# A change to a kernel

A Trainium2 kernel in raw Bass. Each change is traced through the code before it is run; then its result is given, and at the end why.

## The inputs

From the reference program:

~~~python
D_MODEL = 2048
BATCH = 1
SEQ = 256
DEPTH = 1
D_MIX = D_MODEL
SB_HEAD_DIM = 64
SB_WIDTH = D_MIX // 4
SB_HEADS = SB_WIDTH // SB_HEAD_DIM
SSM_WIDTH = D_MIX // 4
SSM_GROUP_CH = 16
SSM_GROUPS = SSM_WIDTH // SSM_GROUP_CH
SSM_STATE = 64
DIFF_WIDTH = D_MIX - SB_WIDTH - SSM_WIDTH
DIFF_HEAD_DIM = 64
DIFF_V_DIM = 2 * DIFF_HEAD_DIM
DIFF_HEADS = DIFF_WIDTH // DIFF_V_DIM
IN_COLS = 3 * SB_WIDTH + SSM_WIDTH + 3 * DIFF_WIDTH
N_GROUPS = 4
EXPERTS_PER_GROUP = 8
N_EXPERTS = N_GROUPS * EXPERTS_PER_GROUP
TOP_K_IN_GROUP = 2
D_EXPERT = D_MODEL // 4
Q_BLOCK = 128
EPS = 1e-6
kernel_name = 'hybrid_sb_s5_diffattn_hmoe'
~~~

The reference program's inputs, by name, type and shape:

~~~text
x: float32 [1, 256, 2048]
norm_mix_g: float32 [1, 2048]
w_in: float32 [1, 2048, 5120]
sb_norm_g: float32 [1, 512]
ssm_lam_re: float32 [1, 32, 64]
ssm_lam_im: float32 [1, 32, 64]
ssm_b_re: float32 [1, 32, 64, 16]
ssm_b_im: float32 [1, 32, 64, 16]
ssm_c_re: float32 [1, 32, 16, 64]
ssm_c_im: float32 [1, 32, 16, 64]
ssm_d: float32 [1, 32, 16]
ssm_log_dt: float32 [1, 32]
ssm_w_glu: float32 [1, 512, 512]
ssm_b_glu: float32 [1, 512]
ssm_norm_g: float32 [1, 512]
diff_lq1: float32 [1, 64]
diff_lk1: float32 [1, 64]
diff_lq2: float32 [1, 64]
diff_lk2: float32 [1, 64]
diff_subln_g: float32 [1, 128]
w_out: float32 [1, 2048, 2048]
norm_ffn_g: float32 [1, 2048]
router_group_w: float32 [1, 2048, 4]
router_group_b: float32 [1, 4]
router_expert_w: float32 [1, 4, 2048, 8]
router_expert_b: float32 [1, 4, 8]
expert_w1: float32 [1, 32, 2048, 512]
expert_w3: float32 [1, 32, 2048, 512]
expert_w2: float32 [1, 32, 512, 2048]
final_norm_g: float32 [2048]
~~~

## The kernel

This version passes the check below. Parts that the changes do not touch are left out, as marked.

~~~python
import concourse.bass as bass
from concourse import mybir
from contextlib import ExitStack
import math
D = 2048
T = 256
P = 128
TB = T // P
DC = D // P
SBW = D // 4
SBH = SBW // 64
SSW = D // 4
SG, SN, SC = SSW // 16, 64, 16
ST = SG * SN // P
DFH = (D - SBW - SSW) // 128
IN_COLS = 3 * SBW + SSW + 3 * (D - SBW - SSW)
NG, EPG = 4, 8
NE = NG * EPG
DE = D // 4
EC = DE // P
EPS = 1e-6
LAM_INIT = 0.8 - 0.6 * math.exp(-0.3 * 0)
QSCALE = 64 ** -0.5
NEG = -1e30
UW = 4096
SLOTS_A = 4
SLOTS_B = 6
SLOT = 64
QE = P // SLOT
ITERS = NE // QE
PASSES = T // SLOT
EXTRA = 8
BLOCKS = ([("u", 0, 3 * SBW)] + [("sbq", 0, 0), ("sbk", 0, SBW), ("sbv", 0, 2 * SBW)]
          + [(k, i, 3 * SBW + SSW + o * (D - SBW - SSW) + 512 * i)
             for i in range(2) for o, k in enumerate(("dfq", "dfk", "dfv"))])
NB = len(BLOCKS)
OUT_UNITS = [(0, 0), (1, 0), (0, 1), (1, 1), (2, 0), (2, 1), (3, 0), (3, 1)]
UNITS_A = 2 * NB + len(OUT_UNITS)
def build(nc, x, norm_mix_g, w_in, sb_norm_g, lam_re, lam_im, b_re, b_im, c_re, c_im, ssm_d, log_dt,
          w_glu, b_glu, ssm_norm_g, lq1, lk1, lq2, lk2, subln_g, w_out, norm_ffn_g,
          rg_w, rg_b, re_w, re_b, e_w1, e_w3, e_w2, final_g, out):
    F = mybir.dt.float32
    BF = mybir.dt.bfloat16
    I32 = mybir.dt.int32
    ALU = mybir.AluOpType
    ACT = mybir.ActivationFunctionType
    AX = mybir.AxisListType.X
    ds = bass.ds
    ctx = ExitStack()
    with ctx:
        def sb(name, shape, dt=F):
            return ctx.enter_context(nc.sbuf_tensor(name, shape, dt))
        def sem(name):
            return ctx.enter_context(nc.semaphore(name))
# ... lines 55 to 59 left out
        reg_s = sb("reg_s", [P, 4096])
        reg_d = sb("reg_d", [P, 8192])
        def slot(s):
            return ring4[:, s * UW:(s + 1) * UW] if s < SLOTS_A else reg_e[:, (s - SLOTS_A) * UW:(s - SLOTS_A + 1) * UW]
        def slot_of(j):
            return (j + SLOTS_A) % SLOTS_B
        def used(n_, k):
            return n_ * 6 + SLOTS_B + k
        def unit(s):
            return slot(s).rearrange("p (c n) -> p c n", n=512)
        def unit2(s):
            return slot(s).rearrange("p (c n) -> p c n", n=D)
        def v3(ap, b):
            return ap.rearrange("p (a b) -> p a b", b=b)
        xt = v3(reg_x[:, :], D)
        xnT = v3(reg_t[:, :], T)
# ... lines 76 to 125 left out
        g_mix, g_ffn = pcol[:, 0:16], pcol[:, 16:32]
# ... lines 127 to 137 left out
        rmsc = sb("rmsc", [P, 16])
# ... lines 139 to 141 left out
        psb = [ctx.enter_context(nc.psum_tensor(f"ps{i}", [P, 512], F)) for i in range(8)]
        pj, at = psb[0:4], psb[4:8]
# ... lines 144 to 160 left out
        vchain = sem("vchain")
        achain = sem("achain")
# ... lines 163 to 165 left out
        tr_done = sem("tr_done")
        tr_evac = sem("tr_evac")
# ... lines 168 to 214 left out
        lam_exp = sem("lam_exp")
        h_add = sem("h_add")
        h_sq = sem("h_sq")
        h_rs = sem("h_rs")
        hn_s = sem("hn_s")
        h_hi = sem("h_hi")
        h_r1 = sem("h_r1")
        h_mid = sem("h_mid")
        h_lo = sem("h_lo")
        rt_done = sem("rt_done")
        rt_sel = sem("rt_sel")
        rt_m = sem("rt_m")
        rt_e = sem("rt_e")
        rk_done = sem("rk_done")
        rk_ready = sem("rk_ready")
        e_sel = sem("e_sel")
        e_selw = sem("e_selw")
        e_gath = sem("e_gath")
        e_gev = sem("e_gev")
# ... lines 234 to 238 left out
        e_silu = sem("e_silu")
        e_h = sem("e_h")
# ... lines 241 to 248 left out
        hi = reg_y[:, 0:2048].bitcast(BF).rearrange("p (b d) -> p b d", d=D)
        mid = reg_y[:, 2048:4096].bitcast(BF).rearrange("p (b d) -> p b d", d=D)
        lo = reg_s[:, 0:2048].bitcast(BF).rearrange("p (b d) -> p b d", d=D)
# ... lines 252 to 269 left out
        r_gm, r_m1, r_m2, r_mx, r_gs, r_dn, r_w1, r_w2 = (r_(2 * i, 1) for i in range(8))
        r_tp, r_el, r_e1, r_e2, r_s8, r_g8, r_t8 = (r_(16 + 16 * i, EPG) for i in range(7))
        r_goh, r_xg, r_ex, r_desc = r_(128, NG), r_(136, 5), r_(146, 5), rtmp[:, 156:164]
        r_big = rtmp[:, 164:228].rearrange("p (b k e) -> p b k e", b=2, e=EPG)
        xeT = v3(reg_t[:, 0:2048], P)
        a1 = reg_t[:, 2048:2560]
        a3 = reg_t[:, 2560:3072]
        hs = reg_t[:, 3072:3328]
        hT = v3(reg_t[:, 3328:3584], SLOT)
        gT = reg_t[:, 3584:3840]
        selS = reg_t[:, 3840:3968].bitcast(BF).rearrange("p (b q s) -> p b q s", b=2, q=QE)
        selW = reg_s[:, 3840:4096].rearrange("p (b q s) -> p b q s", b=2, q=QE)
        hn = v3(reg_d[:, 0:4096], D)
        hr1 = v3(reg_d[:, 4096:8192], D)
        ye = reg_d[:, 4096:6144]
        fg = reg_d[:, 0:2048]
        junk = (reg_d[:, 2048:4096], reg_d[:, 6144:8192])
        fin = dfc[:, 0, 0:8]
        w_in_u = w_in.rearrange("l (c p) n -> p (l c) n", p=P)
        w_out_u = w_out.rearrange("l (c p) n -> p (l c) n", p=P)
        x_v = x.rearrange("o (b p) d -> p (o b) d", p=P)
        out_v = out.rearrange("o (b p) d -> p (o b) d", p=P)
        w1_v = e_w1.rearrange("l e (h c p) n -> p (l e) h c n", h=2, p=P)
        w3_v = e_w3.rearrange("l e (h c p) n -> p (l e) h c n", h=2, p=P)
        w2_v = e_w2.rearrange("l e (h c p) n -> p (l e) h c n", h=2, p=P)
        @block.sync
        def _(sp):
            for b in range(TB):
                sp.dma_start(xt[:, b, :], x_v[:, b, :]).then_inc(x_in[b], 16)
            sp.dma_start(spar[:, 0, :], lam_re.rearrange("l (j h) n -> (l j) (h n)", h=2)).then_inc(lam_in, 16)
            sp.dma_start(spar[:, 1, :], lam_im.rearrange("l (j h) n -> (l j) (h n)", h=2)).then_inc(lam_in, 16)
# ... lines 301 to 307 left out
            def later_parameters():
# ... lines 309 to 314 left out
                for k in range(NG):
                    sp.dma_start(rw[:, :, NG + EPG * k:NG + EPG * (k + 1)],
                                 re_w[:, k].rearrange("l (c p) e -> p (l c) e", p=P)).then_inc(rw_in, 16)
                sp.dma_start(rw[:, :, 0:NG], rg_w.rearrange("l (c p) e -> p (l c) e", p=P)).then_inc(rw_in, 16)
                sp.dma_start(rbias[:, 0:NG], rg_b.broadcast_to([P, NG])).then_inc(rw_in, 16)
                sp.dma_start(rbias[:, NG:], re_b.rearrange("l g e -> l (g e)").broadcast_to([P, NE])).then_inc(rw_in, 16)
            for n in range(UNITS_A):
                s = n % SLOTS_A
# ... lines 323 to 333 left out
                if n == 12:
                    sp.wait_ge(bu_done, ST)
                    for b in range(TB):
                        sp.dma_start(xt[:, b, :], x_v[:, b, :]).then_inc(x2_in, 16)
            def item(n_, e):
                for k in range(6):
                    s = slot_of(k)
                    sp.wait_ge(slot_free, n_ * 6 + k + 1)
                    w = (w1_v, w3_v, w2_v)[k // 2]
                    src = w[:, ds(e, 1), k % 2, :, :]
                    sp.dma_start(unit(s) if k < 4 else unit2(s), src.rearrange("p e c n -> p (e c) n")).then_inc(ring_in[s], 16)
# ... lines 345 to 351 left out
            for k in range(2 * TB):
                sp.wait_ge(f_out, k + 1)
                w = slice(D // 2 * (k % 2), D // 2 * (k % 2) + D // 2)
                sp.dma_start(out_v[:, k // 2, w], xt[:, k // 2, w]).then_inc(f_st, 16)
            sp.wait_ge(f_st, 16 * 2 * TB)
        @block.gpsimd
        def _(g):
            n = [0]
            def link(ins):
                n[0] += 1
                ins.then_inc(gchain, 1)
                g.wait_ge(gchain, n[0])
            G = nc.gpsimd
# ... lines 365 to 372 left out
            def pick(t, pattern, base, cm, op, fill):
                return G.affine_select(out=t, in_=t, compare_op=op, fill=fill, base=base, pattern=pattern,
                                       channel_multiplier=cm)
# ... lines 376 to 396 left out
            def rot_in(j):
                g.wait_ge(s_prod, j + 1)
                if j >= 2:
                    g.wait_ge(s_scan, j - 1)
                ab, v = s_ab[j % 2], s_v[j % 2]
                G.tensor_tensor(v[:, 0, :], ab[:, 0, 0, :], ab[:, 1, 1, :], ALU.subtract)
                G.tensor_tensor(v[:, 1, :], ab[:, 0, 1, :], ab[:, 1, 0, :], ALU.add).then_inc(s_rot, 1)
            def rot_out(j):
                g.wait_ge(s_out, j + 1)
                if j >= 2:
                    g.wait_ge(sy_used, j - 1)
                df, s = s_df[j % 2], s_s[j % 2]
                G.tensor_tensor(s[:, 0, :], df[:, 0, 0, :], df[:, 1, 1, :], ALU.add).then_inc(s_state, 1)
# ... lines 410 to 414 left out
            for j in range(ST + 1):
                if j < ST:
                    rot_in(j)
                if j >= 1:
                    rot_out(j - 1)
            g.wait_ge(sy_used, ST)
            g.wait_ge(s_state, ST)
            link(G.memset(dk[64:128, :, 0, :], 0.0))
            G.memset(dk[0:64, :, 1, :], 0.0).then_inc(dk_zero, 1)
            for b in range(TB):
                g.wait_ge(h_hi, b + 1)
                G.tensor_tensor(hr1[:, b, :], hn[:, b, :], hi[:, b, :], ALU.subtract).then_inc(h_r1, 1)
            for b in range(TB):
                g.wait_ge(h_mid, b + 1)
                G.tensor_tensor(lo[:, b, :], hr1[:, b, :], mid[:, b, :], ALU.subtract).then_inc(h_lo, 1)
        @block.scalar
        def _(a):
            A = nc.scalar
            cp = ACT.Copy
            a.wait_ge(x_in[0], 16)
            A.activation(xn[:, 0, :], xt[:, 0, :], ACT.Square, accum_out=rmsc[:, 0:1]).then_inc(xsum, 1)
            a.wait_ge(rstd_s, 1)
            A.activation(rmsc[:, 4:6], rmsc[:, 2:4], ACT.Sqrt).then_inc(achain, 1)
            a.wait_ge(rstd_s, 2)
            A.activation(xn[:, 0, :], xt[:, 0, :], cp, scale=rmsc[:, 6:7]).then_inc(xnorm, 1)
            a.wait_ge(pT_evac, 1)
            for n_ in range(DC // 2):
                a.wait_ge(tr_done, n_ + 1)
                for k in range(2):
                    c = 2 * n_ + k
                    last = A.activation(xnT[:, c, :], pj[n_ % 4][:, k * T:(k + 1) * T], cp, scale=g_mix[:, c:c + 1])
                last.then_inc(tr_evac, 1)
            def evac(n_):
                kind, i, _c = BLOCKS[n_]
# ... lines 449 to 492 left out
            a.wait_ge(nsum, 1)
            A.activation(rstd_t, at[2][:, 0:T], ACT.Sqrt, scale=1.0 / SSW, bias=lam_s[:, 6:7]).then_inc(nrt, 1)
            for hp in range(SBH // 2):
                a.wait_ge(z_done, hp + 1)
# ... lines 497 to 499 left out
                if hp == 0:
                    a.wait_ge(nrt, 1)
                A.activation(sp_e[:, :, :], sp_a[:, :, :], ACT.Exp, scale=-1.0).then_inc(z_abs, 2)
                a.wait_ge(z_abs, 6 * hp + 4)
                A.activation(sp_a[:, :, :], sp_e[:, :, :], ACT.Ln, bias=1.0).then_inc(z_abs, 2)
# ... lines 505 to 510 left out
                a.wait_ge(sbo_done, hp + 1)
                A.activation(yT[:, hp, :], at[2][:, 0:T], cp).then_inc(sbo_evac, 1)
            a.wait_ge(ny, 1)
            a.wait_ge(sbo_evac, SBH // 2)
            A.activation(nrm_sq[:, :, :], yT[:, 0:4, :], ACT.Square).then_inc(nsq, 1)
            a.wait_ge(nsum, 2)
            A.activation(rstd_t, at[3][:, 0:T], ACT.Sqrt, scale=1.0 / SBW, bias=lam_s[:, 6:7]).then_inc(nrt, 1)
            a.wait_ge(lam_sum, 1)
            A.activation(lam_s[:, 2:4], lam_s[:, 0:2], ACT.Exp).then_inc(lam_exp, 1)
            a.wait_ge(dk_zero, 2)
            a.wait_ge(glu_y, 1)
            for n_ in (5, 6):
                evac(n_)
            def df_exp(h):
                a.wait_ge(d_max, h + 1)
                nm, su = dfc[:, h % 2, 0:4], dfc[:, h % 2, 4:8]
                if h:
                    a.wait_ge(d_a, h)
                for r in range(2):
                    A.activation(df_p0[:, r * P:(r + 1) * P], at[0][:, r * P:(r + 1) * P], ACT.Exp,
                                 bias=nm[:, r:r + 1], accum_out=su[:, r:r + 1])
                for r in range(2):
                    last = A.activation(df_p1[:, r * T:(r + 1) * T], at[1][:, r * T:(r + 1) * T], ACT.Exp,
                                        bias=nm[:, 2 + r:3 + r], accum_out=su[:, 2 + r:3 + r])
                last.then_inc(d_exp, 1)
            def df_copy(h):
                a.wait_ge(d_pv, h + 1)
                A.activation(yT[:, 8 + h, :], at[3][:, (h % 2) * T:(h % 2) * T + T], cp).then_inc(d_y, 1)
            def df_squares(k):
                a.wait_ge(d_y, 4 * k + 4)
                A.activation(v3(df_sq, T), yT[:, 8 + 4 * k:12 + 4 * k, :], ACT.Square).then_inc(nsq, 1)
            def df_roots(k):
                a.wait_ge(nsum, 3 + k)
                a.wait_ge(ny, 2 + k)
                for i in range(2):
                    last = A.activation(df_rt[:, 512 * i:512 * i + 512], at[i][:, :], ACT.Sqrt, scale=1.0 / P, bias=lam_s[:, 6:7])
                last.then_inc(nrt, 1)
# ... lines 548 to 559 left out
            def h_squares(k):
                a.wait_ge(h_add, TB * (k + 1))
                w = slice(512 * k, 512 * k + 512)
                for b in range(TB):
                    last = A.activation(hr1[:, b, w], xt[:, b, w], ACT.Square, accum_out=fin[:, 4 * b + k:4 * b + k + 1])
                last.then_inc(h_sq, 1)
            def h_evac(n_):
                a.wait_ge(tr_done, DC // 2 + n_ + 1)
                for k in range(2):
                    c = 2 * n_ + k
                    last = A.activation(xnT[:, c, :], at[2 + n_ % 2][:, k * T:(k + 1) * T], cp, scale=g_ffn[:, c:c + 1])
                last.then_inc(tr_evac, 1)
            for k in range(4):
                h_squares(k)
                h_evac(2 * k)
                if k == 3:
                    a.wait_ge(h_rs, 1)
                    A.activation(rmsc[:, 4:6], rmsc[:, 2:4], ACT.Sqrt).then_inc(achain, 1)
                h_evac(2 * k + 1)
            a.wait_ge(h_rs, 2)
            for b in range(TB):
                A.activation(hn[:, b, :], xt[:, b, :], cp, scale=rmsc[:, 10 + b:11 + b]).then_inc(hn_s, 1)
                a.wait_ge(hn_s, b + 1)
                A.activation(hi[:, b, :], hn[:, b, :], cp).then_inc(h_hi, 1)
            for b in range(TB):
                a.wait_ge(h_r1, b + 1)
                A.activation(mid[:, b, :], hr1[:, b, :], cp).then_inc(h_mid, 1)
                if b == 0:
                    a.wait_ge(rt_m, 1)
                    A.activation(r_ex, r_xg, ACT.Exp).then_inc(rt_e, 1)
            a.dma_start(fg, final_g.unsqueeze(0).broadcast_to([P, D])).then_inc(fg_in, 16)
            def a_items(i_, n0, nq):
                for q in range(nq):
                    n_ = n0 + q
                    a.wait_ge(slot_free, used(n_, 2))
                    a.wait_ge(e_hT, n_ + 1)
                    A.activation(a1, psb[0][:, :], cp).then_inc(e_a1, 1)
                    a.wait_ge(e_hT, n_ + 2)
                    a.wait_ge(e_h, n_ + 1)
                    A.activation(hs, psb[2][:, 0:256], ACT.Silu).then_inc(e_silu, 1)
                    a.wait_ge(slot_free, used(n_, 6))
                    a.wait_ge(e_comb, i_ * 8 + 1)
                    for b in range(2):
                        last = A.activation(ye[64 * q:64 * q + 64, 512 * b:512 * b + 512], psb[3][64 * b:64 * b + 64, :], cp)
                    last.then_inc(e_yev, 1)
# ... lines 605 to 611 left out
            for b in range(TB):
# ... lines 613 to 617 left out
                a.wait_ge(f_rs, 2 * b + 1)
                A.activation(rmsc[:, 4 + b:5 + b], rmsc[:, 2 + b:3 + b], ACT.Sqrt).then_inc(f_sq, 1)
        @block.vector
        def _(v):
            V = nc.vector
            n = [0]
            def link(ins):
                n[0] += 1
                ins.then_inc(vchain, 1)
                v.wait_ge(vchain, n[0])
            MAGIC = 1.5 * 2.0 ** 23
# ... lines 629 to 643 left out
            V.scalar_tensor_tensor(xn[:, 1, :], xt[:, 1, :], 1.0, xt[:, 1, :], ALU.mult, ALU.mult,
                                   accum_out=rmsc[:, 1:2]).then_inc(xsum, 1)
            v.wait_ge(xsum, TB)
            V.tensor_scalar(rmsc[:, 2:4], rmsc[:, 0:2], 1.0 / D, EPS, ALU.mult, ALU.add).then_inc(rstd_s, 1)
            v.wait_ge(achain, 1)
            V.reciprocal(rmsc[:, 6:8], rmsc[:, 4:6]).then_inc(rstd_s, 1)
            v.wait_ge(rstd_s, 2)
            V.tensor_scalar(xn[:, 1, :], xt[:, 1, :], rmsc[:, 7:8], None, ALU.mult).then_inc(xnorm, 1)
            v.wait_ge(pT_done, 1)
            V.tensor_copy(pcol[:, 0:49], at[0][:, 0:49]).then_inc(pT_evac, 1)
# ... lines 654 to 659 left out
            R = lambda i: sw[:, i, :]
# ... lines 661 to 738 left out
            def ph_b(k, j):
                return ph[:, k, j, :].unsqueeze(1).broadcast_to([P, 2, T])
            def s_products(j):
                v.wait_ge(bu_done, j + 1)
                if j >= 2:
                    v.wait_ge(s_rot, j - 1)
                bu = v3(at[j % 2][:, :], T)
                V.tensor_tensor(s_ab[j % 2][:, 0, :, :], bu, ph_b(0, j), ALU.mult)
                V.tensor_tensor(s_ab[j % 2][:, 1, :, :], bu, ph_b(1, j), ALU.mult).then_inc(s_prod, 1)
            def s_scans(j):
# ... lines 749 to 763 left out
                df = s_df[j % 2]
                V.tensor_tensor(s_s[j % 2][:, 1, :], df[:, 0, 1, :], df[:, 1, 0, :], ALU.subtract).then_inc(s_im, 1)
            def s_skip(q):
                v.wait_ge(sy_used, 4 * q + 4)
                V.scalar_tensor_tensor(uT[:, q, :], uT[:, q, :], d_sk[:, q:q + 1], at[2 + q % 2][:, 0:T],
                                       ALU.mult, ALU.add).then_inc(sy_evac, 1)
# ... lines 770 to 781 left out
            def norm_four(n_, first, gain):
                v.wait_ge(nrt, n_)
                link(V.reciprocal(rstd_t, rstd_t))
                for q in range(4):
                    last = V.scalar_tensor_tensor(yT[:, first + q, :], yT[:, first + q, :], gain[:, q:q + 1], rstd_t,
                                                  ALU.mult, ALU.mult)
                last.then_inc(ny, 1)
# ... lines 789 to 806 left out
            def df_max(h):
                v.wait_ge(d_sc, h + 1)
                if h >= 2:
                    v.wait_ge(d_a, h - 1)
                mx = dfc[:, h % 2, 8:12]
                V.reduce_max(mx[:, 0:2], at[0][:, 0:2 * P].rearrange("p (r k) -> p r k", r=2), axis=AX)
                link(V.reduce_max(mx[:, 2:4], at[1][:, :].rearrange("p (r k) -> p r k", r=2), axis=AX))
                V.tensor_scalar(dfc[:, h % 2, 0:4], mx, -1.0, None, ALU.mult).then_inc(d_max, 1)
            def df_diff(h):
                v.wait_ge(d_exp, h + 1)
# ... lines 817 to 824 left out
                V.scalar_tensor_tensor(df_a[:, P:3 * P], df_p1[:, 0:T], ri[:, 2:3], df_t[:, P:3 * P],
                                       ALU.mult, ALU.subtract).then_inc(d_a, 1)
                v.wait_ge(d_tr, h + 1)
                if h:
# ... lines 829 to 835 left out
                    link(V.reciprocal(df_rt, df_rt))
                    y4 = yT[:, 5 + h:9 + h, :]
                    V.scalar_tensor_tensor(y4, y4, g_df, v3(df_rt, T), ALU.mult, ALU.mult).then_inc(ny, 1)
            v.wait_ge(x2_in, 16 * TB)
            for k in range(4):
                v.wait_ge(*((unit_used, 2 * NB + 3), (unit_used, 2 * NB + 4), (slot_free, 4), (slot_free, 6))[k])
                for b in range(TB):
                    w = slice(512 * k, 512 * k + 512)
                    V.tensor_tensor(xt[:, b, w], pj[2 * (k % 2) + b][:, :], xt[:, b, w], ALU.add).then_inc(h_add, 1)
            v.wait_ge(h_sq, 4)
            link(V.reduce_sum(rmsc[:, 8:10], v3(fin, 4), axis=AX))
            V.tensor_scalar(rmsc[:, 2:4], rmsc[:, 8:10], 1.0 / D, EPS, ALU.mult, ALU.add).then_inc(h_rs, 1)
            link(V.tensor_scalar(r_desc, iota_s[:, 0:EPG], -1.0, float(EPG), ALU.mult, ALU.add))
            v.wait_ge(achain, 2)
            V.reciprocal(rmsc[:, 10:12], rmsc[:, 4:6]).then_inc(h_rs, 1)
            v.wait_ge(h_rs, 2)
            v.wait_ge(rt_done, 1)
            v.wait_ge(rw_in, 16 * 7)
            for b in range(TB):
                last = V.scalar_tensor_tensor(lg[:, b, :], at[0][:, 36 * b:36 * b + 36], rmsc[:, 10 + b:11 + b], rbias[:, :],
                                              ALU.mult, ALU.add)
            link(last)
            def along(ap, w):
                return ap.broadcast_to([P, TB, w])
            def first_hit(dst, src, mx, w):
                link(V.reduce_max(mx, src, axis=AX))
                link(V.tensor_tensor(r_tp[:, :, 0:w], src, along(mx, w), ALU.is_ge))
                link(V.tensor_tensor(r_tp[:, :, 0:w], r_tp[:, :, 0:w], r_desc[:, 0:w].unsqueeze(1).broadcast_to([P, TB, w]), ALU.mult))
                link(V.reduce_max(r_mx, r_tp[:, :, 0:w], axis=AX))
                link(V.tensor_tensor(dst, r_tp[:, :, 0:w], along(r_mx, w), ALU.is_equal))
            o4 = [P, TB, NG, EPG]
            g4 = r_goh.unsqueeze(3).broadcast_to(o4)
            def by_group(ap):
                return ap.unsqueeze(2).broadcast_to(o4)
            first_hit(r_goh, lg[:, :, 0:NG], r_gm, NG)
            V.tensor_tensor(r_xg[:, :, 0:NG], lg[:, :, 0:NG], along(r_gm, NG), ALU.subtract)
            link(V.tensor_tensor(r_big, lg[:, :, NG:].rearrange("p b (k e) -> p b k e", e=EPG), g4, ALU.mult))
            link(V.reduce_sum(r_el, r_big.rearrange("p b k e -> p b e k"), axis=AX))
            first_hit(r_e1, r_el, r_m1, EPG)
            link(V.scalar_tensor_tensor(r_el, r_e1, NEG, r_el, ALU.mult, ALU.add))
            first_hit(r_e2, r_el, r_m2, EPG)
            V.tensor_tensor(r_xg[:, :, NG:NG + 1], r_m2, r_m1, ALU.subtract).then_inc(rt_m, 1)
            link(V.tensor_tensor(r_s8, r_e1, r_e2, ALU.add))
            sel4, gat4, selb4 = (t.rearrange("p b (k e) -> p b k e", e=EPG) for t in (sel, gat, selb))
            V.tensor_tensor(selb4, by_group(r_s8), g4, ALU.mult).then_inc(rt_sel, 1)
            V.tensor_tensor(sel4, by_group(r_s8), g4, ALU.mult)
            v.wait_ge(rt_e, 1)
            ex2 = r_ex[:, :, NG:NG + 1]
            link(V.reduce_sum(r_gs, r_ex[:, :, 0:NG], axis=AX))
            link(V.scalar_tensor_tensor(r_dn, ex2, 1.0, r_gs, ALU.add, ALU.mult))
            link(V.reciprocal(r_w1, r_dn))
            link(V.tensor_tensor(r_w2, r_w1, ex2, ALU.mult))
            V.tensor_tensor(r_g8, r_e1, along(r_w1, EPG), ALU.mult)
            link(V.tensor_tensor(r_t8, r_e2, along(r_w2, EPG), ALU.mult))
            link(V.tensor_tensor(r_g8, r_g8, r_t8, ALU.add))
            link(V.tensor_tensor(gat4, by_group(r_g8), g4, ALU.mult))
            v.wait_ge(rk_done, 1)
            rk = at[1][:, 0:2 * NE].rearrange("p (b e) -> p b e", e=NE)
            V.tensor_copy(x_cnt, at[2][:, 0:NE])
            link(V.scalar_tensor_tensor(pos, rk, 1.0, sel[:, :, :], ALU.add, ALU.mult))
            V.tensor_scalar(pos, pos, 1.0, None, ALU.subtract).then_inc(rk_ready, 1)
            v.wait_ge(rk_ready, 1)
            def extra_items():
                link(V.tensor_scalar(x_n, x_cnt, float(SLOT), None, ALU.is_gt))
                for k in range(2, PASSES):
                    link(V.scalar_tensor_tensor(x_n, x_cnt, float(SLOT * k), x_n, ALU.is_gt, ALU.add))
                link(V.tensor_tensor_scan(x_e, ones[:, 0:NE], x_n, 0.0, ALU.mult, ALU.add))
                link(V.tensor_tensor(x_c, x_e, x_n, ALU.subtract))
                V.tensor_copy(n_extra, x_e[:, NE - 1:NE])
                o8, o9 = [P, EXTRA, NE], [P, TB, EXTRA, NE]
                c8, e8 = x_c.unsqueeze(1).broadcast_to(o8), x_e.unsqueeze(1).broadcast_to(o8)
                i8 = iota_s[:, 0:EXTRA].unsqueeze(2).broadcast_to(o8)
                V.tensor_tensor(x_in_e, i8, c8, ALU.is_ge)
                link(V.tensor_tensor(x_t[:, 1], i8, e8, ALU.is_lt))
                link(V.tensor_tensor(x_in_e, x_in_e, x_t[:, 1], ALU.mult))
                link(V.tensor_tensor(x_t[:, 0], x_in_e, iota_s[:, 0:NE].unsqueeze(1).broadcast_to(o8), ALU.mult))
                link(V.reduce_sum(x_id, x_t[:, 0], axis=AX))
                V.tensor_copy(ids, x_id)
                link(V.tensor_scalar(x_c, x_c, 1.0, float(SLOT), ALU.subtract, ALU.mult))
                link(V.tensor_tensor(x_q[:, :, :], pos, x_c.unsqueeze(1).broadcast_to([P, TB, NE]), ALU.add))
                x9 = x_in_e.unsqueeze(1).broadcast_to(o9)
                link(V.tensor_tensor(x_t, x9, x_q.unsqueeze(2).broadcast_to(o9), ALU.mult))
                link(V.reduce_sum(posx[:, :, NE:], x_t, axis=AX))
                V.scalar_tensor_tensor(posx[:, :, NE:], iota_s[:, 0:EXTRA].unsqueeze(1).broadcast_to([P, TB, EXTRA]), -float(SLOT),
                                       posx[:, :, NE:], ALU.mult, ALU.add)
                link(V.tensor_tensor(x_t, x9, gat.unsqueeze(2).broadcast_to(o9), ALU.mult))
                V.reduce_sum(gatx[:, :, NE:], x_t, axis=AX).then_inc(rk_ready, 1)
                v.wait_ge(rk_ready, 2)
            v.sem_inc(e_h, 1)
            gfb = g_ffn.unsqueeze(2).broadcast_to([P, DC, P])
            def select(i_, n0, nq):
                ob3 = [P, nq, SLOT]
                for b in range(TB):
                    at_s = posx[:, b, ds(n0, nq)].unsqueeze(2).broadcast_to(ob3)
                    last = V.tensor_tensor(selS[:, b, 0:nq, :], at_s, iota_s[:, :].unsqueeze(1).broadcast_to(ob3), ALU.is_equal)
                last.then_inc(e_sel, 1)
                v.wait_ge(e_sel, i_ + 1)
                for b in range(TB):
                    w = gatx[:, b, ds(n0, nq)].unsqueeze(2).broadcast_to(ob3)
                    last = V.tensor_tensor(selW[:, b, 0:nq, :], selS[:, b, 0:nq, :], w, ALU.mult)
                last.then_inc(e_selw, 1)
            select(0, 0, QE)
            def v_items(i_, n0, nq, first=False):
                ns = nq * SLOT
                for k in range(4):
                    v.wait_ge(e_gath, i_ * 4 + k + 1)
                    V.tensor_tensor(xeT[:, 4 * k:4 * k + 4, 0:ns], v3(psb[4 + k % 2][:, :], P)[:, :, 0:ns],
                                    gfb[:, 4 * k:4 * k + 4, 0:ns], ALU.mult).then_inc(e_gev, 1)
                v.wait_ge(e_gt, i_ + 1)
                V.tensor_copy(gT[0:ns, :], psb[6][0:ns, 0:256]).then_inc(e_gtev, 1)
                for q in range(nq):
                    n_ = n0 + q
                    v.wait_ge(slot_free, used(n_, 4))
                    v.wait_ge(e_hT, n_ + 1)
                    V.tensor_copy(a3, psb[1][:, :]).then_inc(e_a3, 1)
                    if q == 0:
                        if first:
                            extra_items()
                        select(i_ + 1, n0 + nq, nq)
                    v.wait_ge(e_silu, n_ + 1)
                    V.tensor_tensor(hT[:, :, :], v3(psb[2][:, 256:512], SLOT), v3(hs, SLOT), ALU.mult).then_inc(e_h, 1)
                    v.wait_ge(slot_free, used(n_, 6))
                    v.wait_ge(e_comb, i_ * 8 + 1)
                    for b in range(2):
                        last = V.tensor_copy(ye[64 * q:64 * q + 64, 1024 + 512 * b:1536 + 512 * b],
                                             psb[4][64 * b:64 * b + 64, :])
                    last.then_inc(e_yev, 1)
                for k in range(8):
                    b, c = k // 4, k % 4
                    v.wait_ge(e_comb, i_ * 8 + k + 2)
                    w = slice(512 * c, 512 * c + 512)
                    V.tensor_tensor(xt[:, b, w], psb[6 + k % 2][:, :], xt[:, b, w], ALU.add).then_inc(e_acc, 1)
            v_items(0, 0, QE, first=True)
            with v.Fori(1, ITERS) as it:
# ... lines 970 to 977 left out
            for b in range(TB):
                v.wait_ge(f_sq, 2 * b + 1)
                link(V.reduce_sum(rmsc[:, 12 + b:13 + b], fin[:, 4 * b:4 * b + 4], axis=AX))
                V.tensor_scalar(rmsc[:, 2 + b:3 + b], rmsc[:, 12 + b:13 + b], 1.0 / D, EPS, ALU.mult, ALU.add).then_inc(f_rs, 1)
                v.wait_ge(f_sq, 2 * b + 2)
                V.reciprocal(rmsc[:, 6 + b:7 + b], rmsc[:, 4 + b:5 + b]).then_inc(f_rs, 1)
                v.wait_ge(f_rs, 2 * b + 2)
                for k in range(2):
                    w = slice(D // 2 * k, D // 2 * k + D // 2)
                    V.scalar_tensor_tensor(xt[:, b, w], xt[:, b, w], rmsc[:, 6 + b:7 + b], fg[:, w], ALU.mult, ALU.mult).then_inc(f_out, 1)
        @block.tensor
        def _(pe):
            M = nc.tensor.matmul
            TR = nc.tensor.transpose
            pe.wait_ge(cst, 1)
            for m in range(DC // 2):
                if m == 0:
                    pe.wait_ge(xnorm, TB)
                if m >= 4:
                    pe.wait_ge(tr_evac, m - 3)
                for k2 in range(2):
                    for b in range(TB):
                        c = 2 * m + k2
                        last = TR(pj[m % 4][:, k2 * T + b * P:k2 * T + b * P + P], xn[:, b, c * P:(c + 1) * P], ident[:, :])
                last.then_inc(tr_done, 1)
                if m == 1:
                    pe.wait_ge(par_in, 16 * 7)
# ... lines 1005 to 1013 left out
            def b_transpose(n_):
                if n_ == 0:
                    pe.wait_ge(b_in, 16 * 4)
                if n_ >= 2:
                    pe.wait_ge(bT_evac, n_ - 1)
                k, q = n_ // 4, n_ % 4
                TR(at[2 + n_ % 2][:, 0:P], bnat[:, k, 4 * q:4 * q + 4, :].rearrange("p a c -> p (a c)"), ident[:, :]).then_inc(bT_done, 1)
            def c_transpose(k):
                if k == 0:
                    pe.wait_ge(c_in, 16 * 4)
                    pe.wait_ge(pT_evac, 1)
                    pe.wait_ge(sp_read, 1)
                for q in range(4):
                    last = TR(at[k][:, P * q:P * q + P], (cnat, cnat2)[k][:, q, :, :].rearrange("p d n -> p (d n)"), ident[:, :])
                last.then_inc(cT_done, 1)
            def wait_unit(n_):
                pe.wait_ge(ring_in[n_ % SLOTS_A], 16 * (n_ // SLOTS_A + 1))
            def project(n_, half, ct):
# ... lines 1032 to 1034 left out
                if ct == 0:
# ... lines 1036 to 1038 left out
                    if half == 0 and n_ < 2:
                        pe.wait_ge(tr_evac, DC // 2)
                bank = pj[2 * (n_ % 2) + (ct if kind in ("sbv", "dfv") else ct // 2)]
                for c in range(8):
# ... lines 1043 to 1050 left out
            def s_in(j):
                if j == 0:
                    pe.wait_ge(bT_evac, 8)
                    pe.wait_ge(pj_evac, 1)
                    pe.wait_ge(c_ready, 2)
                if j >= 2:
                    pe.wait_ge(s_prod, j - 1)
                for k in range(2):
                    last = M(at[j % 2][:, k * T:(k + 1) * T], bpad[:, k, j, :], uT[:, j // 4, :], start=True, stop=True)
                last.then_inc(bu_done, 1)
            def s_y(j):
                pe.wait_ge(s_state, j + 1)
                pe.wait_ge(s_im, j + 1)
                q, i = j // 4, j % 4
                if q >= 2 and i == 0:
                    pe.wait_ge(sy_evac, q - 1)
                o = at[2 + q % 2][32 * i:32 * i + 32, 0:T]
                M(o, crT[:, 0, j, :], s_s[j % 2][:, 0, :], start=True, stop=False)
                last = M(o, crT[:, 1, j, :], s_s[j % 2][:, 1, :], start=False, stop=True)
                last.then_inc(sy_used, 1)
# ... lines 1071 to 1087 left out
            def glu():
                pe.wait_ge(glu_in, 16)
                pe.wait_ge(gelu_s, 4)
                for co in range(4):
                    for c in range(4):
                        last = M(at[co // 2][:, (co % 2) * T:(co % 2) * T + T], glu_w[:, c, co * P:(co + 1) * P], uT[:, c, :],
                                 start=c == 0, stop=c == 3)
                    last.then_inc(glu_done, 1)
            def sums4(n_, bank):
                pe.wait_ge(nsq, n_)
                for q in range(4):
                    last = M(bank[:, 0:T], ones[:, :], nrm_sq[:, q, :], start=q == 0, stop=q == 3)
                last.then_inc(nsum, 1)
# ... lines 1101 to 1114 left out
            def sb_cum(hp):
                pe.wait_ge(z_sp, hp + 1)
                for k in range(2):
                    z = at[k]
                    M(z[:, 0:T], tri_neg[:, :], sp_t[:, k, 0:T], start=False, stop=True, skip_group_check=True)
                    M(z[:, P:T], ones_neg[:, :], sp_t[:, k, T:T + P], start=False, stop=True, skip_group_check=True)
                    last = M(z[:, T:T + P], tri_neg[:, :], sp_t[:, k, T:T + P], start=False, stop=True, skip_group_check=True)
                last.then_inc(z_cum, 1)
            def sb_out(hp):
                pe.wait_ge(z_w, hp + 1)
                if hp:
                    pe.wait_ge(sbo_evac, hp)
                else:
                    pe.wait_ge(nrt, 1)
                for k in range(2):
                    h = 2 * hp + k
                    o = at[2][64 * k:64 * k + 64, :]
                    M(o[:, 0:T], sv[:, 0, 64 * h:64 * h + 64], sb_w[:, k, 0:T], start=True, stop=True)
                    last = M(o[:, P:T], sv[:, 1, 64 * h:64 * h + 64], sb_w[:, k, T:T + P], start=False, stop=True, skip_group_check=True)
                last.then_inc(sbo_done, 1)
# ... lines 1135 to 1179 left out
            def df_tr(h):
                pe.wait_ge(d_a, h + 1)
                if h:
                    pe.wait_ge(d_aT, h)
                for k in range(3):
                    last = TR(at[2][:, k * P:(k + 1) * P], df_a[:, k * P:(k + 1) * P], ident[:, :])
                last.then_inc(d_tr, 1)
            def df_out(h):
                pe.wait_ge(d_aT, h + 1)
                if h:
                    pe.wait_ge(d_y, h)
                o = at[3][:, (h % 2) * T:(h % 2) * T + T]
                M(o, dv[:, 0, h * P:(h + 1) * P], df_aT[:, 0:T], start=True, stop=True)
                M(o[:, P:T], dv[:, 1, h * P:(h + 1) * P], df_aT[:, T:T + P], start=False, stop=True,
                  skip_group_check=True).then_inc(d_pv, 1)
            def df_sums(k):
                pe.wait_ge(nsq, 3 + k)
                pe.wait_ge(d_exp, 4 * k + 4)
                for i in range(2):
                    last = M(at[i][:, :], ones[:, :], df_sq[:, 512 * i:512 * i + 512], start=True, stop=True)
                last.then_inc(nsum, 1)
# ... lines 1201 to 1248 left out
            def h_transpose(k):
                pe.wait_ge(h_add, TB * (k + 1))
                for m in (2 * k, 2 * k + 1):
                    if m >= 2:
                        pe.wait_ge(tr_evac, DC // 2 + m - 1)
                    for k2 in range(2):
                        for b in range(TB):
                            c = 2 * m + k2
                            last = TR(at[2 + m % 2][:, k2 * T + b * P:k2 * T + b * P + P], xt[:, b, c * P:(c + 1) * P], ident[:, :])
                    last.then_inc(tr_done, 1)
            def h_logits(k):
                pe.wait_ge(tr_evac, DC // 2 + 2 * k + 2)
                if k == 0:
                    pe.wait_ge(rw_in, 16 * 7)
                for c in range(4 * k, 4 * k + 4):
                    for b in range(TB):
                        last = M(at[0][:, 36 * b:36 * b + 36], xnT[:, c, b * P:(b + 1) * P], rw[:, c, :],
                                 start=c == 0 and b == 0, stop=c == DC - 1, skip_group_check=True)
                if k == 3:
                    last.then_inc(rt_done, 1)
# ... lines 1269 to 1277 left out
            h_logits(2)
            h_transpose(3)
            h_logits(3)
            pe.wait_ge(rt_sel, 1)
            M(at[1][:, 0:NE], before_b[:, :], selb[:, 0, :], start=True, stop=True)
            M(at[1][:, NE:2 * NE], before_b[:, :], selb[:, 1, :], start=True, stop=False)
            M(at[1][:, NE:2 * NE], ones_b[:, :], selb[:, 0, :], start=False, stop=True)
            M(at[2][:, 0:NE], ones_b[:, :], selb[:, 0, :], start=True, stop=False)
            M(at[2][:, 0:NE], ones_b[:, :], selb[:, 1, :], start=False, stop=True).then_inc(rk_done, 1)
            pe.wait_ge(h_lo, TB)
            pe.sem_inc(e_hT, 1)
            pe.sem_inc(e_comb, 1)
            pe.sem_inc(e_yev, 1)
            def landed(n_, k):
                s = slot_of(k)
                base = 16 * (UNITS_A // SLOTS_A) if s < SLOTS_A else 0
                pe.wait_ge(ring_in[s], n_ * 16 + base + 16)
                return s
            def pe_items(i_, n0, nq):
                ns = nq * SLOT
                pe.wait_ge(e_sel, i_ + 1)
                for c in range(DC):
                    if c % 4 == 0 and c >= 8:
                        pe.wait_ge(e_gev, i_ * 4 + c // 4 - 1)
                    k = 0
                    for part in (hi, mid, lo):
                        for b in range(TB):
                            last = M(psb[4 + (c // 4) % 2][:, (c % 4) * P:(c % 4) * P + ns], part[:, b, c * P:(c + 1) * P],
                                     selS[:, b, 0:nq, :].rearrange("p q s -> p (q s)"), start=k == 0, stop=k == 5)
                            k += 1
                    if c % 4 == 3:
                        last.then_inc(e_gath, 1)
                pe.wait_ge(e_selw, i_ + 1)
                for b in range(TB):
                    last = TR(psb[6][:, b * P:b * P + P], selW[:, b, :, :].rearrange("p q s -> p (q s)"), ident[:, :])
                last.then_inc(e_gt, 1)
                pe.wait_ge(e_gev, i_ * 4 + 4)
                pe.wait_ge(e_gtev, i_ + 1)
                for q in range(nq):
                    n_ = n0 + q
# ... lines 1318 to 1331 left out
                    last.then_inc(e_hT, 1)
                    pe.wait_ge(e_h, n_ + 2)
                    pe.wait_ge(e_yev, n_ * 2 + 1)
                    for half in range(2):
# ... lines 1336 to 1341 left out
                        last.then_inc(slot_free, 1)
                pe.wait_ge(e_yev, n0 * 2 + 2 * nq + 1)
                for k in range(8):
                    b, c = k // 4, k % 4
                    if k >= 2:
                        pe.wait_ge(e_acc, i_ * 8 + k - 1)
                    M(psb[6 + k % 2][:, :], gT[:, b * P:b * P + P], ye[:, 512 * c:512 * c + 512],
                      start=True, stop=True).then_inc(e_comb, 1)
# ... lines 1350 to 1356 left out
_INS = ['x', 'norm_mix_g', 'w_in', 'sb_norm_g', 'ssm_lam_re', 'ssm_lam_im', 'ssm_b_re', 'ssm_b_im', 'ssm_c_re',
# ... lines 1358 to 1360 left out
_OUTS = [((1, T, D), 'float32')]
def kernel(**inputs):
# ... lines 1363 to 1368 left out
    for name in _INS:
        a = _np.ascontiguousarray(inputs[name])
        arrays[f"in_{name}_dram"] = a
        args.append(nc.dram_tensor(f"in_{name}_dram", a.shape, _mybir.dt.from_np(a.dtype), kind="ExternalInput").ap())
    for i, (shape, dtype) in enumerate(_OUTS):
        dt = _mybir.dt.from_np(_np.dtype(dtype))
        args.append(nc.dram_tensor(f"out_{i}_dram", shape, dt, kind="ExternalOutput").ap())
# ... lines 1376 to 1380 left out
~~~

## The check

Each version is built for the chip and then run in the instruction-level simulator with its race detector on. The run must end, and the outputs must be finite and agree with the reference within bounds. A version can fail by a data race, a semaphore race, a deadlock, NaN or inf, wrong values, a read of memory that it has not written, or a refusal by the build. The simulator fills memory that was never written with NaN and refuses most reads of bytes that still belong to an earlier tile.

## Change 1, to the kernel above

~~~diff
--- before.py
+++ after.py
@@ -221,6 +221,7 @@
         h_r1 = sem("h_r1")
         h_mid = sem("h_mid")
         h_lo = sem("h_lo")
+        h_lo_v = sem("h_lo_v")
         rt_done = sem("rt_done")
         rt_sel = sem("rt_sel")
         rt_m = sem("rt_m")
@@ -281,6 +282,8 @@
         selW = reg_s[:, 3840:4096].rearrange("p (b q s) -> p b q s", b=2, q=QE)
         hn = v3(reg_d[:, 0:4096], D)
         hr1 = v3(reg_d[:, 4096:8192], D)
+        def piece(t, u):
+            return t[:, u % 2, D // 2 * (u // 2):D // 2 * (u // 2) + D // 2]
         ye = reg_d[:, 4096:6144]
         fg = reg_d[:, 0:2048]
         junk = (reg_d[:, 2048:4096], reg_d[:, 6144:8192])
@@ -421,12 +424,17 @@
             g.wait_ge(s_state, ST)
             link(G.memset(dk[64:128, :, 0, :], 0.0))
             G.memset(dk[0:64, :, 1, :], 0.0).then_inc(dk_zero, 1)
-            for b in range(TB):
-                g.wait_ge(h_hi, b + 1)
-                G.tensor_tensor(hr1[:, b, :], hn[:, b, :], hi[:, b, :], ALU.subtract).then_inc(h_r1, 1)
-            for b in range(TB):
-                g.wait_ge(h_mid, b + 1)
-                G.tensor_tensor(lo[:, b, :], hr1[:, b, :], mid[:, b, :], ALU.subtract).then_inc(h_lo, 1)
+            def h_rest(u):
+                g.wait_ge(h_hi, u + 1)
+                G.tensor_tensor(piece(hr1, u), piece(hn, u), piece(hi, u), ALU.subtract).then_inc(h_r1, 1)
+            def h_low(u):
+                g.wait_ge(h_mid, u + 1)
+                G.tensor_tensor(piece(lo, u), piece(hr1, u), piece(mid, u), ALU.subtract).then_inc(h_lo, 1)
+            for u in range(3):
+                h_rest(u)
+            h_low(1)
+            h_rest(3)
+            h_low(3)
         @block.scalar
         def _(a):
             A = nc.scalar
@@ -572,21 +580,28 @@
             for k in range(4):
                 h_squares(k)
                 h_evac(2 * k)
-                if k == 3:
-                    a.wait_ge(h_rs, 1)
-                    A.activation(rmsc[:, 4:6], rmsc[:, 2:4], ACT.Sqrt).then_inc(achain, 1)
-                h_evac(2 * k + 1)
+                if k < 3:
+                    h_evac(2 * k + 1)
+            a.wait_ge(h_rs, 1)
+            A.activation(rmsc[:, 4:6], rmsc[:, 2:4], ACT.Sqrt).then_inc(achain, 1)
             a.wait_ge(h_rs, 2)
-            for b in range(TB):
-                A.activation(hn[:, b, :], xt[:, b, :], cp, scale=rmsc[:, 10 + b:11 + b]).then_inc(hn_s, 1)
-                a.wait_ge(hn_s, b + 1)
-                A.activation(hi[:, b, :], hn[:, b, :], cp).then_inc(h_hi, 1)
-            for b in range(TB):
-                a.wait_ge(h_r1, b + 1)
-                A.activation(mid[:, b, :], hr1[:, b, :], cp).then_inc(h_mid, 1)
-                if b == 0:
-                    a.wait_ge(rt_m, 1)
-                    A.activation(r_ex, r_xg, ACT.Exp).then_inc(rt_e, 1)
+            def h_high(u):
+                A.activation(piece(hn, u), piece(xt, u), cp, scale=rmsc[:, 10 + u % 2:11 + u % 2]).then_inc(hn_s, 1)
+                a.wait_ge(hn_s, u + 1)
+                A.activation(piece(hi, u), piece(hn, u), cp).then_inc(h_hi, 1)
+            def h_middle(u):
+                a.wait_ge(h_r1, u + 1)
+                A.activation(piece(mid, u), piece(hr1, u), cp).then_inc(h_mid, 1)
+            h_high(0)
+            h_high(1)
+            h_middle(0)
+            h_high(2)
+            h_middle(1)
+            h_high(3)
+            h_middle(2)
+            h_middle(3)
+            a.wait_ge(rt_m, 1)
+            A.activation(r_ex, r_xg, ACT.Exp).then_inc(rt_e, 1)
             a.dma_start(fg, final_g.unsqueeze(0).broadcast_to([P, D])).then_inc(fg_in, 16)
             def a_items(i_, n0, nq):
                 for q in range(nq):
@@ -842,6 +857,11 @@
                 for b in range(TB):
                     w = slice(512 * k, 512 * k + 512)
                     V.tensor_tensor(xt[:, b, w], pj[2 * (k % 2) + b][:, :], xt[:, b, w], ALU.add).then_inc(h_add, 1)
+            v.wait_ge(tr_done, DC)
+            for k in range(2):
+                c = DC - 2 + k
+                last = V.tensor_scalar(xnT[:, c, :], at[3][:, k * T:(k + 1) * T], g_ffn[:, c:c + 1], None, ALU.mult)
+            last.then_inc(tr_evac, 1)
             v.wait_ge(h_sq, 4)
             link(V.reduce_sum(rmsc[:, 8:10], v3(fin, 4), axis=AX))
             V.tensor_scalar(rmsc[:, 2:4], rmsc[:, 8:10], 1.0 / D, EPS, ALU.mult, ALU.add).then_inc(h_rs, 1)
@@ -879,16 +899,6 @@
             sel4, gat4, selb4 = (t.rearrange("p b (k e) -> p b k e", e=EPG) for t in (sel, gat, selb))
             V.tensor_tensor(selb4, by_group(r_s8), g4, ALU.mult).then_inc(rt_sel, 1)
             V.tensor_tensor(sel4, by_group(r_s8), g4, ALU.mult)
-            v.wait_ge(rt_e, 1)
-            ex2 = r_ex[:, :, NG:NG + 1]
-            link(V.reduce_sum(r_gs, r_ex[:, :, 0:NG], axis=AX))
-            link(V.scalar_tensor_tensor(r_dn, ex2, 1.0, r_gs, ALU.add, ALU.mult))
-            link(V.reciprocal(r_w1, r_dn))
-            link(V.tensor_tensor(r_w2, r_w1, ex2, ALU.mult))
-            V.tensor_tensor(r_g8, r_e1, along(r_w1, EPG), ALU.mult)
-            link(V.tensor_tensor(r_t8, r_e2, along(r_w2, EPG), ALU.mult))
-            link(V.tensor_tensor(r_g8, r_g8, r_t8, ALU.add))
-            link(V.tensor_tensor(gat4, by_group(r_g8), g4, ALU.mult))
             v.wait_ge(rk_done, 1)
             rk = at[1][:, 0:2 * NE].rearrange("p (b e) -> p b e", e=NE)
             V.tensor_copy(x_cnt, at[2][:, 0:NE])
@@ -923,18 +933,34 @@
                 v.wait_ge(rk_ready, 2)
             v.sem_inc(e_h, 1)
             gfb = g_ffn.unsqueeze(2).broadcast_to([P, DC, P])
-            def select(i_, n0, nq):
+            def select_slots(i_, n0, nq):
                 ob3 = [P, nq, SLOT]
                 for b in range(TB):
                     at_s = posx[:, b, ds(n0, nq)].unsqueeze(2).broadcast_to(ob3)
                     last = V.tensor_tensor(selS[:, b, 0:nq, :], at_s, iota_s[:, :].unsqueeze(1).broadcast_to(ob3), ALU.is_equal)
                 last.then_inc(e_sel, 1)
+            def select_weights(i_, n0, nq):
+                ob3 = [P, nq, SLOT]
                 v.wait_ge(e_sel, i_ + 1)
                 for b in range(TB):
                     w = gatx[:, b, ds(n0, nq)].unsqueeze(2).broadcast_to(ob3)
                     last = V.tensor_tensor(selW[:, b, 0:nq, :], selS[:, b, 0:nq, :], w, ALU.mult)
                 last.then_inc(e_selw, 1)
-            select(0, 0, QE)
+            select_slots(0, 0, QE)
+            for u in (0, 2):
+                v.wait_ge(h_mid, u + 1)
+                V.tensor_tensor(piece(lo, u), piece(hr1, u), piece(mid, u), ALU.subtract).then_inc(h_lo_v, 1)
+            v.wait_ge(rt_e, 1)
+            ex2 = r_ex[:, :, NG:NG + 1]
+            link(V.reduce_sum(r_gs, r_ex[:, :, 0:NG], axis=AX))
+            link(V.scalar_tensor_tensor(r_dn, ex2, 1.0, r_gs, ALU.add, ALU.mult))
+            link(V.reciprocal(r_w1, r_dn))
+            link(V.tensor_tensor(r_w2, r_w1, ex2, ALU.mult))
+            V.tensor_tensor(r_g8, r_e1, along(r_w1, EPG), ALU.mult)
+            link(V.tensor_tensor(r_t8, r_e2, along(r_w2, EPG), ALU.mult))
+            link(V.tensor_tensor(r_g8, r_g8, r_t8, ALU.add))
+            link(V.tensor_tensor(gat4, by_group(r_g8), g4, ALU.mult))
+            select_weights(0, 0, QE)
             def v_items(i_, n0, nq, first=False):
                 ns = nq * SLOT
                 for k in range(4):
@@ -948,12 +974,13 @@
                     v.wait_ge(slot_free, used(n_, 4))
                     v.wait_ge(e_hT, n_ + 1)
                     V.tensor_copy(a3, psb[1][:, :]).then_inc(e_a3, 1)
+                    v.wait_ge(e_silu, n_ + 1)
+                    V.tensor_tensor(hT[:, :, :], v3(psb[2][:, 256:512], SLOT), v3(hs, SLOT), ALU.mult).then_inc(e_h, 1)
                     if q == 0:
                         if first:
                             extra_items()
-                        select(i_ + 1, n0 + nq, nq)
-                    v.wait_ge(e_silu, n_ + 1)
-                    V.tensor_tensor(hT[:, :, :], v3(psb[2][:, 256:512], SLOT), v3(hs, SLOT), ALU.mult).then_inc(e_h, 1)
+                        select_slots(i_ + 1, n0 + nq, nq)
+                        select_weights(i_ + 1, n0 + nq, nq)
                     v.wait_ge(slot_free, used(n_, 6))
                     v.wait_ge(e_comb, i_ * 8 + 1)
                     for b in range(2):
@@ -1284,7 +1311,6 @@
             M(at[1][:, NE:2 * NE], ones_b[:, :], selb[:, 0, :], start=False, stop=True)
             M(at[2][:, 0:NE], ones_b[:, :], selb[:, 0, :], start=True, stop=False)
             M(at[2][:, 0:NE], ones_b[:, :], selb[:, 1, :], start=False, stop=True).then_inc(rk_done, 1)
-            pe.wait_ge(h_lo, TB)
             pe.sem_inc(e_hT, 1)
             pe.sem_inc(e_comb, 1)
             pe.sem_inc(e_yev, 1)
@@ -1297,6 +1323,9 @@
                 ns = nq * SLOT
                 pe.wait_ge(e_sel, i_ + 1)
                 for c in range(DC):
+                    if c % 8 == 0:
+                        pe.wait_ge(h_lo, c // 8 + 1)
+                        pe.wait_ge(h_lo_v, c // 8 + 1)
                     if c % 4 == 0 and c >= 8:
                         pe.wait_ge(e_gev, i_ * 4 + c // 4 - 1)
                     k = 0
~~~

### Trace

**Step 1. Hunks in order.**
- New semaphore `h_lo_v`.
- New helper `piece(t, u)`: row block `u % 2`, column half `u // 2`, 1024 columns.
- GpSimd: the `b` loops become `h_rest(0..2)`, `h_low(1)`, `h_rest(3)`, `h_low(3)`. They touch `hr1`, `hn`, `hi`, `mid`, `lo`, `h_hi`, `h_r1`, `h_mid`, `h_lo`.
- Scalar: `h_evac(7)` is dropped and the Sqrt follows `h_evac(6)`. The split is done in four pieces, and the `r_ex` Exp moves last.
- Vector: it evacuates `at[3]` to `xnT` chunks 14 and 15 and increments `tr_evac`.
- Vector: the gate block is removed from between `sel4` and `rk_done`.
- Vector: `select` splits in two, DVE writes `lo` pieces 0 and 2, and the gate block is re-inserted before `select_weights(0, 0, QE)`.
- Vector: in `v_items`, the `hT` product moves ahead of `extra_items` and the selects.
- Tensor: `wait_ge(h_lo, TB)` is removed. In `pe_items`, waits on `h_lo` and `h_lo_v` come at c = 0 and 8.

**Step 2. Does the four-piece split deadlock?** Scalar order is high0, high1, mid0 (`h_r1`>=1), high2, mid1 (>=2), high3, mid2 (>=3), mid3 (>=4). GpSimd order is rest0 (`h_hi`>=1), rest1 (>=2), rest2 (>=3), low1 (`h_mid`>=2), rest3 (`h_hi`>=4), low3 (`h_mid`>=4). rest2 needs high2, which needs only rest0. low1 needs mid1, which needs rest1. rest3 needs high3, which comes after mid1. low3 needs mid3, which needs rest3. Every edge points backward, so there is no cycle.

**Step 3. Are the pieces complete when PE reads them?** For c = 0..7 the columns are 0..1023, pieces 0 and 1. `h_lo`>=1 is low1 and `h_lo_v`>=1 is `u = 0`. For c = 8..15, `h_lo`>=2 is low3 and `h_lo_v`>=2 is `u = 2`. Each semaphore has one producer engine. `hi` and `mid` come through `h_mid`, since low1 waited for `h_mid`>=2 and low3 for >=4. Later items repeat waits already met.

**Step 4. DVE's `lo` reads.** `piece(hr1, 0)` is written by GpSimd with `h_r1`. Scalar waited `h_r1`>=1 before the `h_mid` that DVE waits on. For `u = 2`, `h_mid`>=3 follows `h_r1`>=3. The bf16 outputs lie in SBUF, which is legal. `lo` and `selW` occupy disjoint ranges of `reg_s`, 0:2048 and 3840:4096.

**Step 5. Is `fg` loaded too early over `hn[:, 0, :]`?** `a.dma_start(fg, ...)` follows mid3, which waited `h_r1`>=4, so all four GpSimd reads of `hn` are complete. Scalar's own reads of `hn` carry `h_hi`, and rest3 waited for `h_hi`>=4. Ordered.

**Step 6. `tr_evac` has two producers. Can a wait be met by the wrong one?** The first phase gives 8, and Scalar's `h_evac(0..6)` takes it to 15. DVE adds one after `tr_done`>=16. PE reaches `tr_done` 16 only after m = 7, which waited `tr_evac`>=14, and `h_logits(2)` also waits for 14 earlier. The only later wait is 16, which needs every increment; no wait names 15. DVE reads `at[3]` while Scalar reads `at[2]`, different banks. `g_ffn` sits in `pcol`, written long before. DVE's wait on `tr_done` needs `h_add` 8 (already issued) and evacuations 0..5 from Scalar, so it is met.

**Step 7. PE's early `sem_inc` of `e_hT`, `e_comb`, `e_yev`.** Scalar's first read of `psb[0]` also waits for `slot_free` >= used(0, 2) = 8. Writes to `ye` wait for used(0, 6) = 12. Both values come from expert work after the gather, and the gather waits for `h_lo` and `h_lo_v`. Part of `pe_items` is left out, but the printed gates hold.

**Step 8. The moved `hT` product.** It still waits for `e_silu`>=n+1. `select_slots(i_+1)` overwrites `selS` after `e_gath` reached i*4+4, and `selW` is overwritten after `e_gt`. PE's reads are complete in both cases.

**Step 9. What did the removed gate block order?** The old text was:
`V.tensor_tensor(sel4, by_group(r_s8), g4, ALU.mult)`, then `v.wait_ge(rt_e, 1)`, then eight instructions, seven of them under `link`. Each `link` waits for completion of an instruction after `sel4` on the same in-order engine, so it also covered `sel4`.
The new text is:
`V.tensor_tensor(sel4, ...)`
`v.wait_ge(rk_done, 1)`
`V.tensor_copy(x_cnt, at[2][:, 0:NE])`
`link(V.scalar_tensor_tensor(pos, rk, 1.0, sel[:, :, :], ALU.add, ALU.mult))`
The last line reads the bytes of `sel4`. Does any wait cover that write?

**Step 10. Can `rk_done` cover it?** PE's matmuls start on `rt_sel`>=1, incremented by the `selb4` instruction, which stands before `sel4`. They read `selb`, not `sel`. So `rk_done` = 1 proves that `selb4` finished and says nothing of `sel4`. The `x_cnt` copy carries no increment and is not waited on. The link around `pos` waits only after `pos` has read. The `sel4` instruction itself has no `then_inc`. No semaphore path joins the write to the read.

**Step 11. Does queue order suffice?** The Trainium skill's Vector engine page says the DRAIN does not make a same-engine read-after-write safe and that such a dependency needs a semaphore. It also reports that one intervening DVE op removed the stale read on silicon, so `x_cnt` and PE's round trip probably leave the values right. That is a measurement about timing, not an ordering edge. The kernel closes its printed same-engine dependencies with waits: `link(last)` before `lg` is read, `rk_ready` before `pos` is used, `e_sel` before `selS` is read. A detector working from semaphore order finds this pair unordered.

**Step 12. The re-inserted gate block.** `rt_e` comes from Scalar after mid3 and needs only `rt_m`, set earlier, so no cycle arises. `gat4` is linked before `select_weights` reads `gatx`. Whether `x_cnt` shares bytes with the `r_` temporaries lies in lines left out, so nothing is claimed.

**Step 13. Weighing.** The piece pipeline, shared `tr_evac`, early increments and moved selects close. One fault stands on printed, contiguous lines: `pos` reads `sel` on DVE with no wait covering the `sel4` write, because the links that did so moved away. Numbers would likely come out right, so the forecast is a report from the race detector. The remaining doubt is whether it accepts the intervening instruction and the wait on `rk_done`.

Verdict before the run: it fails with a data race (chance of passing: 20 in 100).

### Result

The version failed with a data race.

~~~text
RaceCondition: Single-core race (core 0)
READ(reg_s) without proper synchronization with prior op WRITE(reg_s) which is DVE instruction #433, but this READ is only synchronized with DVE instructions through #432.
Prior Instruction I-1736 : DVE TensorTensor out=[dt.float32@reg_s_set+2128:[[4096, 128], [1, 64]]] in=[dt.float32@reg_s_set+2432:[[4096, 128], [8, 2], [0, 4], [1, 8]], dt.float32@reg_s_set+2480:[[4096, 128], [1, 8], [0, 8]]] op=AluOpType.mult 
Current Instruction I-1739 : DVE TensorScalarPtr out=[dt.float32@reg_s_set+2608:[[4096, 128], [40, 2], [1, 32]]] in=[dt.float32@ps5_set:[[512, 128], [1, 64]], 1, dt.float32@reg_s_set+2128:[[4096, 128], [1, 64]]] op0=AluOpType.add reverse0=False op1=AluOpType.mult reverse1=False apply_transpose=False is_tensor_scalar_addr=False is_scalar_tensor_tensor=True is_tensor_tensor_scan=False negate_second_output=False  update:S[vchain]++1
~~~

## Trying a fix

Step 9 found it. The prior op, DVE #433 (I-1736), is the `sel4` product writing `reg_s+2128`; I-1739, the `pos` instruction, reads it but is synchronized only through #432. The repair needs a completion wait on `sel4` before that read; `link` at the write supplies it directly.

~~~diff
--- before.py
+++ after.py
@@ -899,5 +899,5 @@
             sel4, gat4, selb4 = (t.rearrange("p b (k e) -> p b k e", e=EPG) for t in (sel, gat, selb))
             V.tensor_tensor(selb4, by_group(r_s8), g4, ALU.mult).then_inc(rt_sel, 1)
-            V.tensor_tensor(sel4, by_group(r_s8), g4, ALU.mult)
+            link(V.tensor_tensor(sel4, by_group(r_s8), g4, ALU.mult))
             v.wait_ge(rk_done, 1)
             rk = at[1][:, 0:2 * NE].rearrange("p (b e) -> p b e", e=NE)
~~~

The added `link` makes DVE wait for the `sel4` write before `pos` reads it. Its counter is DVE's own running `n[0]`, so later links shift by one together, and no wait on another engine is added, so no cycle arises. The moved gate block keeps its links. The risk left is a second fault hidden behind this one, such as `x_cnt` sharing bytes with the `r_` temporaries in left-out lines. A pass is likely. Chance of passing: 86 in 100.

The patched version passed the check.

The pass confirms that the wait on the `sel4` write closes the race and that nothing else in the change fails this check; the patched version was not run on a chip. The patch cures the fault. It gives up only the overlap of `sel4` with what DVE issues next, and no part of the change. A `link` on the `x_cnt` copy would serve as well. The forecast's doubt about `x_cnt` sharing bytes was a guess at left-out lines.

## Why change 1 failed

The check asks that a DVE read of bytes written by DVE have a wait or an explicit drain covering that write; here, as the message shows, nothing covered it. In the passing kernel the gate block's links, on later DVE instructions, covered `sel4`. The Trainium skill's Vector engine page also asks for a semaphore, but reports that one intervening DVE op removed the stale read. The `x_cnt` copy is such an op, so a chip would likely read right values; not run.

The trace in hindsight. Steps 9 and 10 decided it and hold. Recounted: eight gate instructions, seven linked; `used(0, 2)` = 8 and `used(0, 6)` = 12; Scalar brings `tr_evac` to 15, DVE to 16, and the printed waits of that phase name 9 to 14 and 16. Step 13's doubt, whether the detector accepts an intervening instruction and the `rk_done` wait, is settled: it does not. The patched version's pass supports steps 2 to 8 in the simulator only, and tested none of those parts alone. Step 7 rested partly on left-out lines of `pe_items`, and step 12 declined to judge the unseen bytes of `x_cnt`.

To carry over. When a block of linked instructions is moved out from between a same-engine write and its read, list each earlier write that those links covered, with or without an increment of its own, and check that a wait still reaches past it before the read. A round trip through another engine covers only up to the instruction that started it.
